# A change to a kernel

A Trainium2 kernel in Tile. Each change is traced through the code before it is run; then its result is given, and at the end why.

## The inputs

From the reference program:

~~~python
D_MODEL = 1024
BATCH = 1
SEQ = 1024
DEPTH = 2
N_A_LAYERS = DEPTH // 2
N_B_LAYERS = DEPTH - N_A_LAYERS
GLA_HEADS = 4
GLA_DK = D_MODEL // 2
GLA_DV = D_MODEL
GLA_HK = GLA_DK // GLA_HEADS
GLA_HV = GLA_DV // GLA_HEADS
GLA_GATE_RANK = 16
GLA_GATE_NORM = 16.0
GLA_CHUNK = 64
DIFF_HEADS = 8
DIFF_HD = D_MODEL // (2 * DIFF_HEADS)
DIFF_VD = 2 * DIFF_HD
DIFF_QK = DIFF_HEADS * 2 * DIFF_HD
DIFF_V = DIFF_HEADS * DIFF_VD
Q_BLOCK = 128
ROPE_THETA = 10000.0
D_FF = 2816
CONV_WIDTH = 3
EPS = 1e-6
kernel_name = 'yoco_gla_diffattn_convffn'
_drawn_inputs = setup_inputs
def setup_inputs(seed: int = 0) -> dict:
    key = jax.random.key(seed)
    ks = jax.random.split(key, 24)
    def nrm(k, shape, scale):
        return jax.random.normal(k, shape, jnp.float32) * scale
    def gain(k, shape):
        return 1.0 + 0.02 * jax.random.normal(k, shape, jnp.float32)
    D = D_MODEL
    return {
        'x': nrm(ks[0], (BATCH, SEQ, D), 1.0),
        'attn_norm_w': gain(ks[1], (DEPTH, D)),
        'ffn_norm_w': gain(ks[2], (DEPTH, D)),
        'gla_w_qkvg': nrm(ks[3], (N_A_LAYERS, D, 2 * GLA_DK + 2 * GLA_DV), D ** -0.5),
        'gla_w_gk1': nrm(ks[4], (N_A_LAYERS, D, GLA_GATE_RANK), D ** -0.5),
        'gla_w_gk2': nrm(ks[5], (N_A_LAYERS, GLA_GATE_RANK, GLA_DK), GLA_GATE_RANK ** -0.5),
        'gla_b_gk': nrm(ks[6], (N_A_LAYERS, GLA_DK), 0.1),
        'gla_onorm_w': gain(ks[7], (N_A_LAYERS, GLA_HV)),
        'gla_w_o': nrm(ks[8], (N_A_LAYERS, GLA_DV, D), GLA_DV ** -0.5),
        'kv_norm_w': gain(ks[9], (D,)),
        'w_kv': nrm(ks[10], (D, DIFF_QK + DIFF_V), D ** -0.5),
        'diff_w_q': nrm(ks[11], (N_B_LAYERS, D, DIFF_QK), D ** -0.5),
        'diff_lambda': nrm(ks[12], (N_B_LAYERS, 4, DIFF_HD), 0.1),
        'diff_subln_w': gain(ks[13], (N_B_LAYERS, DIFF_VD)),
        'diff_w_o': nrm(ks[14], (N_B_LAYERS, DIFF_V, D), DIFF_V ** -0.5),
        'ffn_w_in': nrm(ks[15], (DEPTH, D, 2 * D_FF), D ** -0.5),
        'ffn_conv_w': nrm(ks[16], (DEPTH, CONV_WIDTH, 2 * D_FF), CONV_WIDTH ** -0.5),
        'ffn_conv_b': nrm(ks[17], (DEPTH, 2 * D_FF), 0.02),
        'ffn_w_out': nrm(ks[18], (DEPTH, D_FF, D), D_FF ** -0.5),
        'final_norm_w': gain(ks[19], (D,)),
    }
def setup_inputs(seed=0):
    import zlib
    import numpy as np
    out = dict(_drawn_inputs(seed))
    spreads = {}
    factors = {'ffn_norm_w': 2.716,
     'gla_onorm_w': 3.798,
     'kv_norm_w': 3.954,
     'diff_subln_w': 5.78,
     'final_norm_w': 2.83}
    for name, (base, spread) in spreads.items():
        noise = np.random.default_rng([zlib.crc32(name.encode()), seed]).standard_normal(out[name].shape)
        drawn = base * np.exp(spread * noise) if base else spread * noise
        out[name] = __import__('jax').numpy.asarray(drawn.astype(out[name].dtype))
    for name, factor in factors.items():
        out[name] = (out[name] * factor).astype(out[name].dtype)
    return out
~~~

## The kernel

This version passes the check below. Parts that the changes do not touch are left out, as marked.

~~~python
import math
from collections import deque
from contextlib import ExitStack
import concourse.bass as bass
import concourse.tile as tile
from concourse import mybir
from concourse._compat import with_exitstack
F32 = mybir.dt.float32
F32R = mybir.dt.float32r
BF16 = mybir.dt.bfloat16
AF = mybir.ActivationFunctionType
ALU = mybir.AluOpType
AX = mybir.AxisListType
P = 128
S = 1024
D = 1024
ND = D // P
NB = S // P
HALF = 512
EPS = 1e-6
GH, GK, GV, GR = 4, 128, 256, 16
AH, HD, VD = 8, 64, 128
DFF = 2816
NF = DFF // P
NSLOT = 44
DORD = (0, 4, 1, 5, 2, 6, 3, 7)
T256 = 7
WIN = 4
# ... lines 29 to 35 stand in the diff
LAM_INIT = 0.8 - 0.6 * math.exp(-0.3 * 1)
NEG = -3.0e38
G_ATTN0, G_FFN0, G_FFN1, G_KV, G_ATTN1, G_FINAL = range(6)
@with_exitstack
def trunk(
    ctx: ExitStack,
    tc: tile.TileContext,
    xT: bass.AP,
# ... lines 44 to 50 left out
    w_in: bass.AP,
# ... lines 52 to 64 left out
):
    nc = tc.nc
    PE, ACT, DVE, POOL = nc.tensor, nc.scalar, nc.vector, nc.gpsimd
    const = ctx.enter_context(tc.tile_pool(name="const", bufs=1))
    up = ctx.enter_context(tc.tile_pool(name="up", bufs=NSLOT))
    sm = ctx.enter_context(tc.tile_pool(name="sm", bufs=3))
    pp = ctx.enter_context(tc.tile_pool(name="pp", bufs=8, space=bass.MemoryType.PSUM))
    dram = ctx.enter_context(tc.tile_pool(name="dram", bufs=1, space=bass.MemoryType.DRAM))
    count = [0]
    def uid(s):
        count[0] += 1
        return f"{s}_{count[0]}"
    def U(name, dt=F32):
        return up.tile([P, 1026], dt, tag="u", name=uid(name))[:, 0:1024]
    def rawtile(name):
        return up.tile([P, 1024], F32, tag="raw", name=uid(name), bufs=4)
    def PS(name):
        return pp.tile([P, 512], F32, tag="p", name=uid(name))
    def H(hf):
        return slice(hf * HALF, (hf + 1) * HALF)
    def tt(eng, o, a, b, op):
        eng.tensor_tensor(out=o, in0=a, in1=b, op=op)
    def stt(eng, o, a, s, b, op0, op1):
        eng.scalar_tensor_tensor(out=o, in0=a, scalar=s, in1=b, op0=op0, op1=op1)
    def lo_of(eng, lo, x, hi, scale=1.0):
        stt(eng, lo, x, scale, hi.bitcast(F32), ALU.mult, ALU.subtract)
    ctx.enter_context(tc.manual_schedule(engines={PE.engine, ACT.engine, nc.sync.engine}))
    ACT.preload_act_table_set("natural_log_exp_and_others")
    gains_sb = const.tile([P, 6, ND], F32, name="gains_sb")
    nc.sync.dma_start(gains_sb, gains.rearrange("p (g d) -> p g d", g=6))
    ones = const.tile([P, P], F32, name="ones")
    POOL.memset(ones, 1.0)
    nhalf = const.tile([P, NB], F32, name="nhalf")
    POOL.memset(nhalf, -0.5)
    def gain(g, d):
        return gains_sb[:, g, d:d + 1]
    plan = []
    for c in range(1):
        plan.append((gk1, None))
    for hd in range(GH):
        for j in range(6):
            plan.append((w_gla[hd * 6 + j], None))
# ... lines 107 to 113 stand in the diff
        for j in range(4):
            plan.append((w_v[c * 4 + j], (G_KV, 2 * j, 2)))
    plan_v(0)
    plan_v(1)
    for hh in range(AH):
        plan.append((w_k[hh], (G_KV, 0, 8)))
        plan.append((w_q[hh], (G_ATTN1, 0, 8)))
    for j in range(ND):
# ... lines 122 to 138 stand in the diff
            emit_piece()
# ... lines 140 to 151 stand in the diff
            gi, k0, nk = g
            rv = raw.rearrange("p (k n) -> p k n", k=nk)
            gb = gains_sb[:, gi, k0:k0 + nk].unsqueeze(2).broadcast_to([P, nk, 1024 // nk])
            tt(eng, rv, rv, gb, ALU.mult)
        ACT.activation(hi, raw, AF.Copy)
        if eng is POOL:
            tt(POOL, lo, raw, hi.bitcast(F32), ALU.subtract)
        else:
            lo_of(DVE, lo, raw, hi)
        ready.append((hi, lo))
    def halves(x, name, eng=None):
        t = U(name, F32R)
        ACT.activation(t[:, H(0)], x, AF.Copy)
        if eng is POOL:
            tt(POOL, t[:, H(1)], x, t[:, H(0)].bitcast(F32), ALU.subtract)
# ... lines 167 to 199 stand in the diff
        prefetch(1)
        r = ready.popleft()
        prefetch(AHEAD)
        return r
    def proj_half(w, X, hf, ps=None, ks=range(ND)):
        wh, wl = (t.rearrange("p (k n) -> p k n", k=ND) for t in w)
        o = PS("pf") if ps is None else ps
        for k in ks:
            xh, xl = X[k]
            PE.matmul(o, wh[:, k], xh[:, H(hf)], start=(k == 0), stop=False)
            PE.matmul(o, wl[:, k], xh[:, H(hf)], start=False, stop=False)
            PE.matmul(o, wh[:, k], xl[:, H(hf)], start=False, stop=(k == ND - 1))
        return o
    def proj_F(w, X):
        return [proj_half(w, X, hf) for hf in range(2)]
    def rsqrt_small(y, ssq_ps, n, width, eps=None):
        rsqrt_end(y, width, *rsqrt_begin(ssq_ps, n, width, eps))
    def rsqrt_begin(ssq_ps, n, width, eps=None):
        m = sm.tile([P, NB], F32, tag="rs_m", name=uid("rs_m"))[:, 0:width]
        y0 = sm.tile([P, NB], F32, tag="rs_y", name=uid("rs_y"))[:, 0:width]
        if eps is None:
            DVE.tensor_scalar(out=m, in0=ssq_ps, scalar1=1.0 / n, scalar2=EPS, op0=ALU.mult, op1=ALU.add)
        else:
            stt(DVE, m, ssq_ps, 1.0 / n, eps, ALU.mult, ALU.add)
        tt(POOL, y0, m, nhalf[:, 0:width], ALU.pow)
        return m, y0
    def rsqrt_end(y, width, m, y0):
        t = sm.tile([P, NB], F32, tag="rs_t", name=uid("rs_t"))[:, 0:width]
        tt(DVE, t, m, y0, ALU.mult)
        tt(DVE, t, t, y0, ALU.mult)
        DVE.tensor_scalar(out=t, in0=t, scalar1=-0.5, scalar2=1.5, op0=ALU.mult, op1=ALU.add)
        tt(DVE, y, y0, t, ALU.mult)
    def bcast_rows(col8, sl):
        ps = PS("rb")
        for i, b in enumerate(range(sl.start // P, sl.stop // P)):
            PE.matmul(ps[:, i * P:(i + 1) * P], col8[:, b:b + 1].broadcast_to([P, P]), ident, start=True, stop=True)
        return ps
    def split(x, scale=1.0, eng=DVE):
        xh = U("xh", F32R)
        xl = U("xl", F32R)
        ACT.activation(xh, x, AF.Copy, scale=scale)
        if eng is POOL:
            tt(POOL, xl, x, xh.bitcast(F32), ALU.subtract)
        else:
            lo_of(DVE, xl, x, xh, scale)
        return xh, xl
    class Norm:
        pool_adds = ND - 1
        def __init__(self, g=None, want_split=True):
            self.X, self.n, self.g, self.want = [], 0, g, want_split
        def add(self, x):
            d = self.n
            self.n += 1
            if self.want:
                self.X.append(split(x, scale=1.0 if self.g is None else gain(self.g, d)))
            if d == 0:
                self.acc = U("ssq")
                tt(POOL, self.acc, x, x, ALU.mult)
            else:
                sq = U("sq")
                ACT.activation(sq, x, AF.Square)
                tt(POOL if d < self.pool_adds else DVE, self.acc, self.acc, sq, ALU.add)
        def finish1(self):
            st = PS("st")
            for b in range(NB):
                PE.matmul(st[:, b:b + 1], self.acc[:, b * P:(b + 1) * P], ones[:, 0:1], start=True, stop=True)
            self.rtok = sm.tile([P, NB], F32, tag="rtok", name=uid("rtok"), bufs=2)
            rsqrt_small(self.rtok, st[:, 0:NB], D, NB)
        def finish2(self):
# ... lines 269 to 309 stand in the diff
            self.acc = U("ssq")
            self.rtok = sm.tile([P, NB], F32, tag="rtok", name=uid("rtok"), bufs=2)
            self.rbc = U("rbc")
        def add(self, d, sl, x):
            if sl == H(0) and self.hs is not None:
                nc.sync.dma_start(self.hs[d], x)
            a, x = self.acc[:, sl], x[:, sl]
            if sl not in (H(0), H(1)) or sl.start in self.begun:
                sq = U("sq")[:, 0:sl.stop - sl.start]
                ACT.activation(sq, x, AF.Square)
                tt(DVE, a, a, sq, ALU.add)
            else:
                self.begun.add(sl.start)
                ACT.activation(a, x, AF.Square)
            if self.X[d] is None:
                self.X[d] = (U("xh", F32R), U("xl", F32R)) if self.g is None else U("hg")
            t = self.X[d]
            if self.g is None:
                ACT.activation(t[0][:, sl], x, AF.Copy)
                lo_of(DVE, t[1][:, sl], x, t[0][:, sl])
            else:
                ACT.activation(t[:, sl], x, AF.Copy, scale=gain(self.g, d))
        def finish1(self, sl):
            self.begin(sl)
            self.end(sl)
        def begin(self, sl):
            st = PS("st")
            b0, b1 = sl.start // P, sl.stop // P
            for b in range(b0, b1):
                PE.matmul(st[:, b:b + 1], self.acc[:, b * P:(b + 1) * P], ones[:, 0:1], start=True, stop=True)
            self.rs = rsqrt_begin(st[:, b0:b1], D, b1 - b0)
        def end(self, sl):
            b0, b1 = sl.start // P, sl.stop // P
            rsqrt_end(self.rtok[:, b0:b1], b1 - b0, *self.rs)
        def spread(self, sl):
            ps = bcast_rows(self.rtok, sl)[:, 0:sl.stop - sl.start]
            if self.g is None:
                DVE.tensor_copy(self.rbc[:, sl], ps)
# ... lines 348 to 351 left out
        def finish2(self, sl):
            self.spread(sl)
            if self.g is not None:
                for q in range(sl.start, sl.stop, 256):
                    self.write(slice(q, q + 256), range(ND), (2, 5))
# ... lines 357 to 367 left out
    hs = [[dram.tile([P, S], F32, name=f"hs{l}_{d}") for d in range(ND)] for l in range(2)]
    td = [[dram.tile([P, 7, 2, HALF], F32, name=f"td{l}_{j}") for j in range((NF // 2 + 1) // 2)] for l in range(2)]
    nm = Norm(G_ATTN0)
    X = nm.X
# ... lines 372 to 379 left out
        for hf in range(2):
# ... lines 381 to 389 left out
        for hf in range(2):
# ... lines 391 to 412 left out
    class Decay:
        def __init__(self, hd):
            self.hd = hd
# ... lines 416 to 442 left out
    class Head:
        def __init__(self, hd):
            self.hd = hd
            self.V = [U("v"), U("v")]
            self.W = [U("wg"), U("wg")]
            self.og, self.a, self.ssq = {}, {}, {}
            self.st = None
# ... lines 450 to 482 left out
        def vg(self, n):
            if n == 0:
                self.ws = [take() for _ in range(4)]
            ps = PS("vg")
# ... lines 487 to 522 left out
        def outputs(self, n):
# ... lines 524 to 542 left out
            if i == 0:
                self.ssq[j] = sm.tile([P, NB], F32, tag="ossq", name=uid("ossq"), bufs=2)
# ... lines 545 to 567 left out
    def begin(hd):
        hds[hd] = Head(hd)
# ... lines 570 to 574 left out
        for hf in range(2):
# ... lines 576 to 585 left out
    for hd in range(GH):
# ... lines 587 to 593 left out
        for n in range(NB):
# ... lines 595 to 604 left out
    O = []
    def og_load(k):
        t = rawtile("ogr")
        nc.sync.dma_start(t, od[k // 2][:, k % 2])
        O.append(split(t))
    for k in range(OGP):
        after(GH - 1, 12 - OGP + k, og_load, k)
    def run_side(u):
        for f, a in side.pop(u, ()):
            f(*a)
    for hd in range(GH):
        begin(hd)
        for u in range(12):
            if u < 2:
                hds[hd].q(u)
            elif u < 4:
                hds[hd].k(u - 2)
            else:
                hds[hd].vg(u - 4)
# ... lines 624 to 635 stand in the diff
    prev = hds[GH - 1]
    for e in range(2):
        oh, ol = U("oh", F32R), U("ol", F32R)
        for j in range(2):
            src = prev.og[j][:, H(e)]
# ... lines 641 to 660 stand in the diff
        nonlocal AHEAD
        nonlocal LOADS
        F = nm.f
        FS = ("11", "t2", "21", "t3", "t1", "t4", "22")
        up_tiles = {}
# ... lines 666 to 699 stand in the diff
                for t in ut:
                    POOL.memset(t[:, 0:2], 0.0)
                up_tiles[i] = ut
            w = take()
# ... lines 704 to 711 stand in the diff
                PE.matmul(o, wl, xh, start=False, stop=False)
                PE.matmul(o, wh, xl, start=False, stop=(k == ND // 2 - 1))
            return o
        def conv_0(f, ut):
            c = U("c")
            ACT.activation(c, ut[:, 2:2 + S], AF.Identity, scale=cv[:, l, f, 2:3], bias=cv[:, l, f, 3:4])
            return c
        def conv_1(f, ut, c):
            stt(DVE, c, ut[:, 1:1 + S], cv[:, l, f, 1:2], c, ALU.mult, ALU.add)
            stt(DVE, c, ut[:, 0:S], cv[:, l, f, 0:1], c, ALU.mult, ALU.add)
        ca, cg = {}, {}
        def conv_a(i):
# ... lines 724 to 726 left out
        def conv_g0(i):
            cg[i] = conv_0(NF + i, up_tiles[i][1])
            conv_1(NF + i, up_tiles.pop(i)[1], cg[i])
        def conv_g1(i):
            gt = cg.pop(i)
            ACT.activation(gt, gt, AF.Silu)
            a = ca.pop(i)
            tt(DVE, a, a, gt, ALU.mult)
# ... lines 735 to 738 left out
        def spill_m():
            for dst, src in spills:
                nc.sync.dma_start(dst, src.rearrange("p (n t) -> p n t", n=2) if len(dst.shape) == 3 else src)
            spills.clear()
        def mix(i):
            m, a = ca.pop("m"), ca.pop("a")
            b11, b12, b21, b22 = m[:, H(0)], m[:, H(1)], a[:, H(0)], a[:, H(1)]
# ... lines 746 to 748 left out
            tt(POOL, t[:, H(0)], b12, b11, ALU.subtract)
            tt(POOL, t[:, H(1)], b22, t[:, H(0)], ALU.subtract)
# ... lines 751 to 755 left out
        NJ = NF // 2
        CG = (2, 4, 6, 7, 10)
        SRC = (0, 1, 5, 4, 3, 6, 2)
        E, O, lp, rp, rraw, acc, ht = {}, {}, {}, {}, {}, {}, []
        t1, t2 = {}, {}
# ... lines 761 to 768 left out
        def factors(n, j):
# ... lines 770 to 792 left out
            if j % 2 == 1 or j == NJ - 1:
                del rraw[n, j - j % 2]
        def unit(n, j, d, sl=H(0)):
            if (n, d) not in acc:
                acc[n, d] = PS("out")
            o, w, x = acc[n, d][:, sl], lp[n, j], rp[n, j]
            xh, xl = x[:, sl], x[:, HALF + sl.start:HALF + sl.stop]
            wh, wl = w[:, d * P:(d + 1) * P], w[:, HALF + d * P:HALF + (d + 1) * P]
            cut = n == 6 and l == 1
            PE.matmul(o, wh, xh, start=(j == 0 or cut and j == NJ - LASTF), stop=False)
            PE.matmul(o, wl, xh, start=False, stop=False)
            PE.matmul(o, wh, xl, start=False, stop=(j == NJ - 1 or cut and j == NJ - LASTF - 1))
        def gather(n, d, sl=H(0)):
            o = acc.pop((n, d))
            if n < 2:
                t = (t1, t2)[n]
                if d % 2 == 0:
                    t[d // 2] = U("pt")
                ACT.activation(t[d // 2][:, H(d % 2)], o, AF.Copy)
                return
            h11, h12, h21, h22 = (ht[k][:, H(q)] for k in (d, d + 4) for q in range(2))
            if n == 2:
                p1, p7 = t1[d // 2][:, H(d % 2)], t2[d // 2][:, H(d % 2)]
# ... lines 816 to 821 left out
                if d % 2 == 1:
                    del t1[d // 2], t2[d // 2]
            elif n == 3:
                tt(DVE, h12, o, h12, ALU.add)
                tt(DVE, h22, o, h22, ALU.add)
            elif n == 4:
                tt(DVE, h12, o, h12, ALU.add)
            elif n == 5:
                tt(DVE, h21, o, h21, ALU.add)
            else:
# ... lines 832 to 839 stand in the diff
                        load_w(2 * p - 2)
                    if p in (3, 5):
                        load_r(0, p - 3)
                    if p > 4:
                        factors(0, p - 5)
# ... lines 845 to 857 stand in the diff
        steps = [(n, j) for n in range(7) for j in range(NJ)]
        nl, nf_ = 3, 1
        for g_, (n, j) in enumerate(steps):
            if g_ == CG[0]:
                conv_g1(NF - 2)
            if g_ == CG[1]:
                conv_a(NF - 1)
            if g_ == CG[2]:
                conv_g0(NF - 1)
            if g_ == CG[3]:
                conv_g1(NF - 1)
            if g_ == CG[4]:
                spill_m()
# ... lines 871 to 874 left out
            if 19 <= g_ < 19 + ND:
                t = U("h")
                nc.sync.dma_start(t, hs[l][g_ - 19])
                ht.append(t)
            e = 0 if n < 6 else min(max(j - 1, 0), EX)
            while nl < min(g_ + 4 + e, len(steps) - 1):
                nl += 1
                if steps[nl][1] % 2 == 0:
                    load_r(*steps[nl])
            while nf_ < min(g_ + 2 + e, len(steps) - 1):
                nf_ += 1
                factors(*steps[nf_])
            if n == 4 and j == NJ - 1:
                sink = Late(g, hs[1] if l == 0 else None)
            if n == 6:
                AHEAD, LOADS = 2, 3
                if j > 5:
                    prefetch(min(4, j - 5))
                if j >= NJ - LASTF:
                    continue
            for d in range(4):
                unit(n, j, d)
            del lp[n, j], rp[n, j]
# ... lines 898 to 900 left out
            if l == 1 and n == 6 and j == NJ - LASTF - 1:
                for d in range(4):
                    x = ht[d][:, H(0)]
                    tt(DVE, x, acc.pop((n, d)), x, ALU.add)
            if n == 5 and j < ND:
                sink.add(j, H(1), ht[j])
            if n == 5 and j == ND:
                sink.finish1(H(1))
            if n == 5 and j == ND + 2:
                sink.finish2(H(1))
# ... lines 911 to 913 left out
        for sl in parts:
            for d in range(4):
# ... lines 916 to 918 left out
                if sl.start > 0:
                    (sink.begin, sink.end, sink.spread, lambda sl: None)[d](parts[0])
        lp.clear()
        rp.clear()
        if l == 1:
            sink.write(parts[0], range(4), (0, 1))
            sink.begin(parts[1])
            sink.write(parts[0], range(4, 8), ())
            sink.end(parts[1])
# ... lines 928 to 934 stand in the diff
    sub_sb = const.tile([P, 1], F32, name="sub_sb")
    nc.sync.dma_start(sub_sb, subln)
    maskb = const.tile([P, P], BF16, name="maskb")
    identb = const.tile([P, P], BF16, name="identb")
    DVE.tensor_copy(identb, ident)
    mraw = U("mraw")[:, 0:P]
    nc.sync.dma_start(mraw, maskb_t)
    DVE.tensor_copy(maskb, mraw)
    X = nkv.X
    ls = sm.tile([P, 2], F32, tag="ls", name="ls", bufs=1)
    lj = U("lj")[:, 0:2 * HD].rearrange("p (a d) -> p a d", a=2)
    for j in range(2):
        tt(DVE, lj[:, j], lp[:, 2 * j], lp[:, 2 * j + 1], ALU.mult)
    DVE.tensor_reduce(out=ls, in_=lj, axis=AX.X, op=ALU.add)
    le = sm.tile([P, 2], F32, tag="le", name="le", bufs=1)
    ACT.activation(le, ls, AF.Exp)
    nlam = const.tile([P, 1], F32, name="nlam")
    tt(DVE, nlam, le[:, 1:2], le[:, 0:1], ALU.subtract)
    DVE.tensor_scalar(out=nlam, in0=nlam, scalar1=-LAM_INIT, scalar2=None, op0=ALU.add)
    sub_w = const.tile([P, 1], F32, name="sub_w")
    DVE.tensor_scalar(out=sub_w, in0=sub_sb, scalar1=1.0 - LAM_INIT, scalar2=None, op0=ALU.mult)
    vd = [dram.tile([NB, P, 512], F32, name=f"vd{c}") for c in range(2)]
    kd = [dram.tile([P, S], F32, name=f"kd{i}") for i in range(AH)]
    qd = [dram.tile([P, S], F32, name=f"qd{i}") for i in range(AH)]
    def v_block(c, n, ws):
        vp = PS("vp")
        tk = slice(n * P, (n + 1) * P)
        for k in range(ND):
# ... lines 963 to 965 left out
            PE.matmul(vp, xh[:, tk], wh, start=(k == 0), stop=False)
            PE.matmul(vp, xh[:, tk], wl, start=False, stop=False)
            PE.matmul(vp, xl[:, tk], wh, start=False, stop=(k == ND - 1))
        return vp
    def v_out(c, n, vp):
        vt = U("vt")[:, 0:512]
        ACT.activation(vt, vp, AF.Copy, scale=nkv.rtok[:, n:n + 1])
# ... lines 973 to 1009 left out
    def rope_unit(dst, sc, hf, part):
# ... lines 1011 to 1016 left out
        ps = rp["ps"] = proj_half(rp["w"], X, hf, rp["ps"] if part else None, range(4 * part, 4 * part + 4))
# ... lines 1018 to 1031 left out
    class Attn:
        def __init__(self, hh):
            self.KS, self.q, self.qb = [], [], {}
            self.p, self.ah, self.al, self.sp, self.sq = {}, {}, {}, {}, {}
            self.hh, self.raw, self.vraw = hh, deque(), deque()
        def load(self, j):
# ... lines 1038 to 1041 left out
                r = rawtile("st")
                (self.raw if j < 4 else self.vraw).append(r)
            if j < 4:
                src = (qd, kd)[j // 2][self.hh].rearrange("(a c r) s -> c a r s", a=2, c=2)[j % 2]
# ... lines 1046 to 1068 left out
        def begin(self):
            self.osb = U("osb")
            self.ss = sm.tile([P, NB], F32, tag="ss", name=uid("ss"), bufs=2)
            self.s2 = sm.tile([P, NB], F32, tag="s2", name=uid("s2"), bufs=2)
# ... lines 1073 to 1089 left out
        def weights(self, i):
# ... lines 1091 to 1093 left out
            sums = sm.tile([P, 2, 2], F32, tag="sums", name=uid("sums"))
# ... lines 1095 to 1109 left out
        def combine(self, i):
            L = (i + 1) * P
            es, sums = self.p[i]
# ... lines 1113 to 1119 left out
        def clear(self, p):
            nt = (2 * p + 2 + 3) // 4
            self.ah[p] = [U("ah", F32R) for _ in range(nt)]
            self.al[p] = [U("al", F32R) for _ in range(nt)]
            c0 = ((2 * p + 1) % 4) * 256
            for t in (self.ah[p][-1], self.al[p][-1]):
                POOL.memset(t[:, c0:c0 + P].bitcast(F32), 0.0)
        def turn(self, i):
            p, j = divmod(i, 2)
            a = self.p.pop(i)[0][0]
            for t in range((i + 4) // 4):
# ... lines 1131 to 1135 left out
                src = tp[:, 0:nbk * P].rearrange("p (b q) -> p b q", q=P)
# ... lines 1137 to 1140 left out
        def values(self, p):
# ... lines 1142 to 1150 left out
            sq = sm.tile([P, 256], F32, tag="t256", name=uid("osq"), bufs=T256)
# ... lines 1152 to 1154 left out
        def squares(self, p):
            st = PS("sv")
            sq = self.sq.pop(p)
# ... lines 1158 to 1160 left out
        def norm1(self):
            self.ro = sm.tile([P, NB], F32, tag="ro", name=uid("ro"), bufs=2)
            self.rs = rsqrt_begin(self.ss, VD, NB, self.s2)
        def norm2(self):
            rsqrt_end(self.ro, NB, *self.rs)
        def finish(self):
            for hf in range(2):
                stt(DVE, self.osb[:, H(hf)], self.osb[:, H(hf)], sub_w, bcast_rows(self.ro, H(hf)), ALU.mult, ALU.mult)
    osp = [dram.tile([P, S], F32, name=f"osp{i}") for i in range(AH - 2)]
    h, on, wdo = {}, [], {}
    n1 = Wide(G_FFN1, hs[1])
    def residual(d):
        X[d] = None
        t = U("h")
        nc.sync.dma_start(t, hs[1][d])
# ... lines 1176 to 1181 left out
    def o_split():
        on.append(split(osr.popleft(), eng=OE))
    def wo_unit(g, d, hf, ks=range(4)):
        e, j = divmod(d, 4)
        if (g, j) not in wdo:
            wdo[g, j] = take() + ([None] * 4,)
        wh, wl, ops = wdo[g, j]
        u = e * 2 + hf
        if ops[u] is None:
            ops[u] = PS("dwo")
        o = ops[u]
        sl = H(hf)
        for k in ks:
            wd = slice(k * 2 * P + e * P, k * 2 * P + e * P + P)
            a, b = on[4 * g + k]
            PE.matmul(o, wh[:, wd], a[:, sl], start=(k == 0), stop=False)
            PE.matmul(o, wl[:, wd], a[:, sl], start=False, stop=False)
# ... lines 1199 to 1208 stand in the diff
                on[4 * g:4 * g + 4] = [None] * 4
    steps = AH * NB
    OE = POOL
    KQE, OL, OS, RS, WOB, RE = 48, 47, 49, 49, 51, DVE
    AHEAD, LOADS = 1, 2
    heads = {0: Attn(0)}
# ... lines 1215 to 1218 left out
    for j, (f, *args) in enumerate(kq_units(0) + kq_units(1)):
# ... lines 1220 to 1223 left out
    fill = {s: [] for s in range(-2, steps)}
    def spread(units, s0, s1):
        n = s1 - s0 + 1
# ... lines 1227 to 1233 left out
    spread([(residual, d) for d in DORD], RS, RS + 1)
    spread([(o_load, q) for q in (4, 5)], steps - 4, steps - 3)
    spread([(wo_unit, 0, d, hf) for d in DORD for hf in range(2)], WOB, steps - 1)
    for s in range(-2, steps + 5):
        a, i = divmod(s + 2, NB)
        if a < AH:
            hd = heads[a]
            if i == 0:
                hd.begin()
            hd.scores(i)
        b, j = divmod(s - 1, NB)
        if 0 <= s - 1 < steps and j % 2 == 1:
# ... lines 1246 to 1274 left out
        for f, *args in fill.pop(s, ()):
            f(*args)
        if 0 <= s - 2 < steps:
            b, j = divmod(s - 2, NB)
            if j % 2 == 1:
                heads[b].squares(j // 2)
            if j == NB - 1:
                heads[b].norm1()
        if 0 <= s - 3 < steps:
            b, j = divmod(s - 3, NB)
            if j == NB - 1:
                heads[b].norm2()
        if 0 <= s - 4 < steps:
            b, j = divmod(s - 4, NB)
            if j == NB - 1:
                hd = heads.pop(b)
# ... lines 1291 to 1293 left out
                elif b == AH - 2:
                    last = [split(hd.osb, eng=POOL)]
                else:
                    last.append(split(hd.osb))
        if s == steps - 1:
            AHEAD, LOADS, WENG = 2, 3, DVE
# ... lines 1300 to 1315 stand in the diff
    f = {k: np.asarray(v) for k, v in inputs.items()}
    a = {}
    c = np.ascontiguousarray
    a["xT"] = c(f["x"][0].T.reshape(ND, P, S))
    def pd(v):
        return v.reshape(-1, P).T
    a["gains"] = c(np.concatenate([pd(f["attn_norm_w"][0]), pd(f["ffn_norm_w"][0]), pd(f["ffn_norm_w"][1]),
                                   pd(f["kv_norm_w"]), pd(f["attn_norm_w"][1]), pd(f["final_norm_w"])], axis=1))
    def kt(w, k0=0, nk=ND):
        return w.reshape(ND, P, -1)[k0:k0 + nk].transpose(1, 0, 2).reshape(P, -1)
    g1 = f["gla_w_gk1"][0]
    pad = np.zeros((D, P), np.float32)
    for r in (0, 32, 64):
        pad[:, r:r + GR] = g1
    a["gk1"] = c(kt(pad))
    g2 = f["gla_w_gk2"][0]
    pad = np.zeros((P, GH * GK), np.float32)
    for r in (0, 32, 64, 96):
        pad[r:r + GR] = g2
# ... lines 1335 to 1349 left out
    a["w_in"] = c(np.stack([cols(f["ffn_w_in"][l]) for l in range(2)]))
    cw = np.concatenate([f["ffn_conv_w"], f["ffn_conv_b"][:, None]], axis=1)
    a["conv"] = c(cw.reshape(2, 4, 2 * NF, P).transpose(3, 0, 2, 1).reshape(P, -1))
    a["w_out"] = c(f["ffn_w_out"].reshape(2, NF, P, D))
# ... lines 1354 to 1390 left out
~~~

## The check

Each version is built for the chip and then run in the instruction-level simulator with its race detector on. The run must end, and the outputs must be finite and agree with the reference within bounds. A version can fail by a data race, a semaphore race, a deadlock, NaN or inf, wrong values, a read of memory that it has not written, or a refusal by the build. The simulator fills memory that was never written with NaN and refuses most reads of bytes that still belong to an earlier tile. Tile gives a tile its slot at its first write; tiles of one tag take their slots in the order in which the code first writes them, while other ready work may be reordered; a deadlock over slots is found when the kernel is built. The race detector takes semaphore waits and drains, with what follows from them, as order. Queue order serves between TensorE's matmuls and transposes, except in the row-tile case below; on another engine it does not order a compute instruction's write after an earlier compute instruction's read, whatever the distance. It also counts as data races, when nothing orders them, two engines on one PSUM bank and 32-partition quadrant, reads included; two matmuls from different row tiles of one tiling mode into one bank and quadrant; and two Pool instructions in which different Q7 cores both read or both write the same 16 partitions, the cores being counted from each operand's start partition. A wait on an engine's compute instruction covers its earlier compute instructions. Most reads of SBUF or PSUM bytes last written under another tensor's name are refused, padding included.

## Change 1, to the kernel above

~~~diff
--- before.py
+++ after.py
@@ -29,7 +29,7 @@
 LASTF = 4
 EX = 2
 SK = 1
-PF = (3, 3)
+PF = (4, 4)
 CV = (2, 3, 4, 5)
 VGP = 4
 OGP = 4
@@ -107,7 +107,8 @@
     for d in range(ND):
         plan.append((w_go[DORD[d]], None))
     def plan_ffn(l):
-        for i in range(NF):
+        plan.append((*(w_in[l, q * NF + i] for i in range(2) for q in range(2)), "pair"))
+        for i in range(2, NF):
             plan.append((w_in[l, i], w_in[l, NF + i], "pair"))
     plan_ffn(0)
     def plan_v(c):
@@ -122,17 +123,16 @@
         plan.append((w_do[j], None))
     plan_ffn(1)
     loaded, ready = deque(), deque()
-    nxt, pair, first = [0], [], [True]
+    nxt, pair, held = [0], [], [False]
     LOADS, AHEAD, WENG = 3, 2, DVE
     def emit_load():
-        src, *g = plan[nxt[0]]
+        *srcs, g = plan[nxt[0]]
         nxt[0] += 1
-        raw = rawtile("raw")
-        nc.sync.dma_start(raw, src)
-        if g[-1] == "pair":
-            raw = raw, rawtile("raw")
-            nc.sync.dma_start(raw[1], g[0])
-        loaded.append((raw, g[-1]))
+        raws = []
+        for src in srcs:
+            raws.append(rawtile("raw"))
+            nc.sync.dma_start(raws[-1], src)
+        loaded.append((raws, g))
     def emit_split(eng=None):
         eng = eng or WENG
         if pair:
@@ -140,12 +140,12 @@
             return
         if not loaded:
             emit_load()
-        raw, g = loaded.popleft()
+        raws, g = loaded.popleft()
         if g == "pair":
-            pair.append(pieces(*raw, first[0]))
-            first[0] = False
+            pair.append(pieces(*raws) if len(raws) == 2 else pieces_by_form(raws[0:2], raws[2:4]))
             emit_piece()
             return
+        raw, = raws
         hi = U("wh", F32R)
         lo = U("wl", F32R)
         if g is not None:
@@ -167,33 +167,45 @@
         else:
             lo_of(DVE, t[:, H(1)], x, t[:, H(0)])
         return t
-    def pieces(ra, rg, first):
+    def sums(ra, rg):
         tmp = U("wt")
         a11, a12, a21, a22 = ra[:, H(0)], ra[:, H(1)], rg[:, H(0)], rg[:, H(1)]
         s1, s2 = tmp[:, H(0)], tmp[:, H(1)]
         tt(POOL, s1, a21, a22, ALU.add)
         tt(POOL, s2, s1, a11, ALU.subtract)
         tt(POOL, a21, a11, a21, ALU.subtract)
+        return a11, a12, a21, a22, s1, s2
+    def pieces(ra, rg):
+        a11, a12, s3, a22, s1, s2 = sums(ra, rg)
         yield halves(a11, "wp")
-        if first:
-            yield halves(s1, "wp")
-            yield halves(a12, "wp")
         yield halves(s2, "wp")
         tt(POOL, s2, a12, s2, ALU.subtract)
-        if not first:
-            yield halves(a12, "wp")
-        yield halves(a21, "wp")
-        if not first:
-            yield halves(s1, "wp")
+        yield halves(a12, "wp")
+        yield halves(s3, "wp")
+        yield halves(s1, "wp")
         yield halves(a22, "wp")
         pair.clear()
         yield halves(s2, "wp")
+    def pieces_by_form(*raws):
+        held[0] = True
+        xs = [sums(*r) for r in raws]
+        for q in (0, 1):
+            for x in xs:
+                yield halves(x[q], "wp")
+        for a11, a12, s3, a22, s1, s2 in xs:
+            tt(POOL, a12, a12, s2, ALU.subtract)
+        for q in (1, 4, 5, 2, 3):
+            held[0] = q == 1
+            for x in xs:
+                if q == 3 and x is xs[-1]:
+                    pair.clear()
+                yield halves(x[q], "wp")
     def emit_piece():
         ready.append(next(pair[0]))
     def prefetch(n, eng=None):
         while len(ready) < n and (pair or loaded or nxt[0] < len(plan)):
             emit_split(eng)
-        while nxt[0] < len(plan) and (not loaded if plan[nxt[0]][-1] == "pair" else
+        while nxt[0] < len(plan) and (not loaded and not held[0] if plan[nxt[0]][-1] == "pair" else
                                       len(loaded) + len(ready) < max(n, LOADS)):
             emit_load()
     def take():
@@ -269,41 +281,56 @@
             self.rbc = U("rbc")
             for hf in range(2):
                 DVE.tensor_copy(self.rbc[:, H(hf)], bcast_rows(self.rtok, H(hf)))
-    class Wide(Norm):
-        pool_adds = ND - 1
+    class Wide:
         def __init__(self, g, hs):
-            super().__init__(g, False)
-            self.hs, self.xs, self.later = hs, [], None
+            self.g, self.hs, self.x = g, hs, {}
+            self.acc = U("ssq")
+            self.rtok = sm.tile([P, NB], F32, tag="rtok", name=uid("rtok"), bufs=2)
             self.f = {q: [] for q in ("11", "21", "22", "t1", "t2", "t3", "t4")}
-        def add(self, d, x):
-            nc.sync.dma_start(self.hs[d], x)
-            xs = U("xs")
-            ACT.activation(xs, x, AF.Copy, scale=gain(self.g, d))
-            self.f["11" if d < ND // 2 else "21"].append(halves(xs[:, H(0)], "xp"))
-            self.flush()
-            self.later = d, x, xs
-        def flush(self):
-            if self.later is None:
-                return
-            d, x, xs = self.later
-            self.later = None
-            a, b = xs[:, H(0)], xs[:, H(1)]
-            f = self.f
-            if d < ND // 2:
-                tt(DVE, a, b, a, ALU.subtract)
-                f["t1"].append(halves(a, "xp"))
-                self.xs.append(xs)
+        def add(self, d, hf, x):
+            self.x[d] = x
+            a, b = self.acc[:, H(hf)], x[:, H(hf)]
+            nc.sync.dma_start(self.hs[d][:, H(hf)], b)
+            if d == DORD[0]:
+                ACT.activation(a, b, AF.Square)
             else:
-                t1, b12 = (self.xs[0][:, H(hf)] for hf in range(2))
-                tt(DVE, t1, b, t1, ALU.subtract)
-                tt(POOL, b12, b, b12, ALU.subtract)
-                f["t2"].append(halves(t1, "xp"))
-                tt(DVE, a, a, t1, ALU.subtract)
-                f["t3"].append(halves(b12, "xp", POOL))
-                f["t4"].append(halves(a, "xp"))
-                f["22"].append(halves(b, "xp", POOL))
-                self.xs.pop(0)
-            super().add(x)
+                sq = U("sq")[:, 0:HALF]
+                ACT.activation(sq, b, AF.Square)
+                tt(DVE, a, a, sq, ALU.add)
+        def begin(self, hf):
+            st = PS("st")
+            for b in range(4 * hf, 4 * hf + 4):
+                PE.matmul(st[:, b:b + 1], self.acc[:, b * P:(b + 1) * P], ones[:, 0:1], start=True, stop=True)
+            self.rs = rsqrt_begin(st[:, 4 * hf:4 * hf + 4], D, 4)
+        def end(self, hf):
+            rsqrt_end(self.rtok[:, 4 * hf:4 * hf + 4], 4, *self.rs)
+            self.ps = bcast_rows(self.rtok, H(hf))
+        def scaled(self, d, hf):
+            x = self.x[d][:, H(hf)]
+            stt(DVE, x, x, gain(self.g, d), self.ps, ALU.mult, ALU.mult)
+            return x
+        def factor0(self, d):
+            self.f["11" if d < ND // 2 else "21"].append(halves(self.scaled(d, 0), "xp"))
+        def factors1(self):
+            f, n = self.f, ND // 2
+            a1, a2 = ([self.x[q * n + d][:, H(0)] for d in range(n)] for q in range(2))
+            b2 = [self.scaled(n + d, 1) for d in range(n)]
+            for d in range(n):
+                f["22"].append(halves(b2[d], "xp"))
+            b1 = [self.scaled(d, 1) for d in range(n)]
+            for d in range(n):
+                tt(DVE, a1[d], b1[d], a1[d], ALU.subtract)
+                tt(POOL, b1[d], b2[d], b1[d], ALU.subtract)
+                f["t1"].append(halves(a1[d], "xp"))
+            for d in range(n):
+                tt(DVE, a1[d], b2[d], a1[d], ALU.subtract)
+                f["t2"].append(halves(a1[d], "xp"))
+            for d in range(n):
+                f["t3"].append(halves(b1[d], "xp", POOL))
+            for d in range(n):
+                tt(DVE, a2[d], a2[d], a1[d], ALU.subtract)
+                f["t4"].append(halves(a2[d], "xp"))
+            self.x.clear()
     class Late:
         def __init__(self, g, hs):
             self.g, self.hs, self.X, self.begun, self.ps = g, hs, [None] * ND, set(), {}
@@ -624,12 +651,11 @@
             run_side(12 * hd + u)
     del X
     nf = Wide(G_FFN0, hs[0])
-    wos = [take() for _ in range(2)]
-    pss = [[PS("wo"), PS("wo")] for _ in range(2)]
+    wos = [take() for _ in range(4)]
+    pss = [PS("wo") for _ in range(4)]
     for k in range(ND - 2):
-        for d in range(2):
-            for hf in range(2):
-                proj_half(wos[d], O, hf, pss[d][hf], [k])
+        for d in range(4):
+            proj_half(wos[d], O, 0, pss[d], [k])
         run_side(12 * GH + k)
         if k + OGP < ND - 2:
             og_load(k + OGP)
@@ -641,20 +667,30 @@
             ACT.activation(oh[:, H(j)], src, AF.Copy)
             lo_of(DVE, ol[:, H(j)], src, oh[:, H(j)])
         O.append((oh, ol))
-    for d in range(ND):
-        t = U("h")
-        nc.sync.dma_start(t, xT[DORD[d]])
-        if d >= 2:
-            wos.append(take())
-            pss.append([None, None])
-        if d == ND - 1:
-            prefetch(PF[0])
-        for hf in range(2):
-            ps = proj_half(wos[d], O, hf, pss[d][hf], range(ND - 2 if d < 2 else 0, ND))
+    hx = []
+    for hf in range(2):
+        for d in range(ND):
+            if hf == 0:
+                hx.append(U("h"))
+                nc.sync.dma_start(hx[d], xT[DORD[d]])
+                if d >= 4:
+                    wos.append(take())
+            elif d == ND - 1:
+                prefetch(PF[0])
+            t = hx[d]
+            ps = proj_half(wos[d], O, hf, *((pss[d], range(ND - 2, ND)) if hf == 0 and d < 4 else ()))
             tt(DVE, t[:, H(hf)], ps, t[:, H(hf)], ALU.add)
-        wos[d] = None
-        nf.add(DORD[d], t)
-    del O, wos, pss, t
+            nf.add(DORD[d], hf, t)
+            if hf == 1:
+                wos[d] = None
+                if d == 0:
+                    nf.begin(0)
+                elif d == 1:
+                    nf.end(0)
+                elif d < 6:
+                    nf.factor0(d - 2)
+                    nf.factor0(d + 2)
+    del O, wos, pss, t, hx
     cv = const.tile([P, 2, 2 * NF, 4], F32, name="cv")
     nc.sync.dma_start(cv, conv.rearrange("p (l f c) -> p l f c", l=2, c=4))
     def ffn(l, nm, g):
@@ -666,34 +702,40 @@
         def mid(i, n, o):
             ua, ug = up_tiles[i]
             a1, a2, g1, g2 = (t[:, 2 + q * HALF:2 + (q + 1) * HALF] for t in (ua, ug) for q in range(2))
+            if i < 2:
+                if n == 0:
+                    ACT.activation(g1, o, AF.Copy)
+                elif n == 2:
+                    tt(DVE, a1, o, g1, ALU.add)
+                elif n == 6:
+                    ACT.activation(a2, o, AF.Copy)
+                elif n == 4:
+                    ACT.activation(g2, o, AF.Copy)
+                    tt(DVE, a2, o, a2, ALU.add)
+                elif n == 1:
+                    tt(DVE, g1, o, g1, ALU.add)
+                    tt(POOL, a2, a2, g1, ALU.add)
+                elif n == 3:
+                    tt(DVE, g1, o, g1, ALU.add)
+                    tt(POOL, g2, g2, g1, ALU.add)
+                else:
+                    tt(DVE, g1, o, g1, ALU.add)
+                return
             if n == 0:
                 ACT.activation(a1, o, AF.Copy)
-            elif n == 4 and i == 0:
-                ACT.activation(g2, o, AF.Copy)
             elif n == 1:
                 tt(DVE, a2, o, a1, ALU.add)
-                if i == 0:
-                    POOL.tensor_copy(a1, g1)
             elif n == 2:
-                tt(DVE, g1 if i == 0 else a1, o, a1, ALU.add)
+                tt(DVE, a1, o, a1, ALU.add)
             elif n == 3:
                 tt(DVE, g1, o, a2, ALU.add)
-                if i == 0:
-                    tt(DVE, a2, a2, g2, ALU.add)
-                    tt(DVE, g2, g2, g1, ALU.add)
             elif n == 4:
                 tt(DVE, g2, o, g1, ALU.add)
                 tt(DVE, a2, o, a2, ALU.add)
             elif n == 5:
                 tt(DVE, g1, o, g1, ALU.add)
-                if i > 0:
-                    tt(POOL, ug[:, 2:2 + S], ug[:, 2:2 + S], nm.rbc, ALU.mult)
             else:
                 tt(DVE, a2, o, a2, ALU.add)
-                if i == 0:
-                    nm.finish2()
-                    tt(POOL, ug[:, 2:2 + S], ug[:, 2:2 + S], nm.rbc, ALU.mult)
-                tt(POOL, ua[:, 2:2 + S], ua[:, 2:2 + S], nm.rbc, ALU.mult)
         def product(i, n):
             if n == 0:
                 ut = [up.tile([P, 1026], F32, tag="u", name=uid("u")) for _ in range(2)]
@@ -704,8 +746,6 @@
             o = PS("pf")
             fs = F[FS[n]]
             for k in range(ND // 2):
-                if (i, n, k) == (0, 3, SK):
-                    nm.finish1()
                 wh, wl = w[:, k * P:(k + 1) * P], w[:, HALF + k * P:HALF + (k + 1) * P]
                 xh, xl = fs[k][:, H(0)], fs[k][:, H(1)]
                 PE.matmul(o, wh, xh, start=(k == 0), stop=False)
@@ -832,8 +872,15 @@
                 tt(DVE, h11[:, sl], o[:, sl], h11[:, sl], ALU.add)
                 sink.add(d, sl, ht[d])
         AHEAD = WIN
-        for i in range(NF):
-            for p, n in enumerate(range(7) if i else (0, 4, 2, 1, 3, 5, 6)):
+        for k, (n, i) in enumerate((n, i) for n in (0, 2, 6, 4, 1, 3, 5) for i in range(2)):
+            mid(i, n, product(i, n))
+            if k == 0:
+                nm.begin(1)
+            if k == 1:
+                nm.end(1)
+                nm.factors1()
+        for i in range(2, NF):
+            for p, n in enumerate(range(7)):
                 if i == NF - 1:
                     AHEAD, LOADS = min(WIN, 6 - p), 0
                     if p > 0:
@@ -845,13 +892,14 @@
                 mid(i, n, product(i, n))
                 if i == NF - 1:
                     del F[FS[n]]
-                if i == 0 and n == 4:
-                    nm.flush()
-                if i > 0 and p == CV[0]:
+                if i == 2:
+                    (conv_a, conv_g0, conv_g1, conv_a, conv_g0, conv_g1, lambda i: spill_m())[p](p // 3)
+                    continue
+                if p == CV[0]:
                     conv_a(i - 1)
-                if i > 0 and p == CV[1]:
+                if p == CV[1]:
                     conv_g0(i - 1)
-                if 0 < i < NF - 1 and p == CV[2]:
+                if i < NF - 1 and p == CV[2]:
                     conv_g1(i - 1)
                 if p == CV[3]:
                     spill_m()
@@ -928,7 +976,6 @@
             sink.finish2(parts[1])
         return sink
     nkv = ffn(0, nf, None)
-    first[0] = True
     AHEAD = 2
     lp = U("lp")[:, 0:4 * HD].rearrange("p (a d) -> p a d", a=4)
     nc.sync.dma_start(lp, lam_p.rearrange("p (a d) -> p a d", a=4))
@@ -1199,10 +1246,11 @@
             PE.matmul(o, wh[:, wd], b[:, sl], start=False, stop=(k == 3))
         if 3 not in ks:
             return
+        ops[u] = None
         tt(DVE, h[d][:, sl], o, h[d][:, sl], ALU.add)
+        if g == 1:
+            n1.add(d, hf, h[d])
         if hf == 1:
-            if g == 1:
-                n1.add(d, h.pop(d))
             if e == 1:
                 del wdo[g, j]
             if d == ND - 1:
@@ -1300,16 +1348,24 @@
             o_split()
             o_split()
             on.append(last[0])
-        if s >= steps:
-            for hf in range(2):
-                if s < steps + 3:
-                    wo_unit(1, DORD[s - steps], hf, range(3))
+        if steps <= s < steps + 3:
+            for d in DORD[2 * (s - steps):2 * (s - steps) + 2]:
+                wo_unit(1, d, 0, range(3))
     on.append(last[1])
-    for d in DORD:
-        if d == DORD[-1]:
-            prefetch(PF[1])
-        for hf in range(2):
-            wo_unit(1, d, hf, range(3 if d in DORD[:3] else 0, 4))
+    for hf in range(2):
+        for u, d in enumerate(DORD):
+            if hf == 1 and u == ND - 1:
+                prefetch(PF[1])
+            wo_unit(1, d, hf, range(3 if hf == 0 and u < 6 else 0, 4))
+            if hf == 1:
+                if u == 0:
+                    n1.begin(0)
+                elif u == 1:
+                    n1.end(0)
+                elif u < 6:
+                    n1.factor0(u - 2)
+                    n1.factor0(u + 2)
+    h.clear()
     ffn(1, n1, G_FINAL)
 def _layout(inputs):
     import numpy as np
~~~

### Trace

1. Hunks, in order.
   - `PF` goes from 3 to 4.
   - `plan_ffn` puts four `w_in` blocks in one first entry.
   - `emit_load`/`emit_split` handle a list of `raw` tiles (tag `raw`, 4 slots).
   - `pieces` is cut into `sums`, `pieces` and `pieces_by_form`; `held` gates loads.
   - `Wide` is rewritten: half-wise `add`, `begin`/`end`, `scaled`, `factor0`, `factors1` (tags `u`, `rtok`, `rs_*`, PSUM `p`).
   - The GLA output projection runs `hf` outside `d`, with 4 open banks and eight kept `wos`.
   - `mid` gets an `i < 2` branch, and the `nm.rbc` multiplies go.
   - The first two FFN blocks run interleaved in order (0,2,6,4,1,3,5); `i == 2` carries two convs.
   - `first[0] = True` goes.
   - `wo_unit` and the attention tail run by halves.

2. Do pieces and products still pair up? `FS` gives n=0 "11", 2 "21", 6 "22", 4 "t1", 1 "t2", 3 "t3", 5 "t4". The ordinary `pieces` order gives n=0 a11, 1 s2, 2 a12, 3 s3, 4 s1, 5 a22, 6 a12-s2. `pieces_by_form` yields a11, a12, then (after `tt(POOL, a12, a12, s2, ALU.subtract)`) a12-s2, s1, s2, s3, a22, each for block 0 then block 1. The products run n=0,2,6,4,1,3,5 with `i` inside. All 14 takes match. The subtraction sits after both a12 yields, and Tile orders it behind their reads.

3. Does the new `mid` compute the same sums? With p_n the products, the ordinary branch ends with a1=p0+p2, a2=p0+p1+p4+p6, g2=p0+p1+p3+p4, g1=p0+p1+p3+p5. The new order gives:
   - n0 g1=p0; n2 a1=p2+p0; n6 a2=p6; n4 g2=p4, a2=p4+p6;
   - n1 g1=p0+p1, and a2 adds it;
   - n3 g1 adds p3, and g2 adds g1;
   - n5 g1 adds p5.

   Each quarter is written before it is read. The POOL adds touch only SBUF, as the Trainium skill's PSUM page requires of GpSimd. Values agree.

4. Does `Wide` give the same factors? With a1, b1 the halves for d<4 and a2, b2 for d>=4: t1=b1-a1, then `tt(DVE, a1[d], b2[d], a1[d], ...)` gives t2=b2-t1, t3=b2-b1, t4=a2-t2. The removed code formed the same four. `b1[d]` is overwritten after t1 has read it, and "22" reads an unchanged `b2`. Normalisation now comes before the product, through `scaled`; so removing `nm.rbc` afterwards is consistent. `hs` is stored before `scaled` overwrites `x`, a tracked write after read. In `stt`, only `self.ps` is PSUM, so the one-PSUM-input rule for VectorE holds.

5. Is everything written before use? `factor0` runs at d=2..5 of the second half on indices 0..3 and 4..7, when all first halves exist; appends are in order. `acc` starts by a Square at `DORD[0]` in each half. `begin(0)` follows all first-half adds, and `begin(1)` all second-half ones. `rtok` columns 0-3 and 4-7 are written by the matching `end` before `bcast_rows`. `ut[:, 0:2]` still gets its memset at n=0. Nothing is read unwritten.

6. Can `raw` (4 slots) lock up? The quad takes all four: ra0, rg0, ra1, rg1. Its load needs `loaded` empty, thus the last preceding weight popped; that split does not depend on the quad. `held[0] = True` is set at the first piece, inside `emit_split`, before the load loop of `prefetch` tests it. It becomes False when the first s1 piece is made. By then every read of ra0 and ra1 is written in the code; only s3 and a22 in rg0, rg1 remain, and s1, s2 live in `wt`. Block 2 needs two slots, which the free pool then has. Block 3 loads after block 2 is popped, following `pair.clear()`, with rg0 and rg1 about to end. No wait runs back from those last reads to the new DMA.

7. Can `u` (44 slots) lock up in the output projection? `O` holds 16, eight `wos` 16, `hx` 8, `acc` 1: 41. If AHEAD is still 2, take d=6 starts the quad: two `wt` and one `wp`, so 44 with `hx[7]`; take d=7 wants a second `wp`, the 45th. ACT stands there. What frees a slot? PE does `hf=0, d=7`, then `hf=1, d=0`, which ends `wos[0]`: two slots. Those matmuls need weights and `O` already made, and PSUM banks freed by DVE adds, neither behind that ACT copy. `begin(0)`, which needs the later `sq`, comes after these matmuls on PE. Then 42+`wp`+`sq` = 44. From d=2, two `xp` come as two weight tiles go. Tight, but it drains. Changes of AHEAD in omitted lines are not visible.

8. And at the FFN start? `x` 8, `xp` 8, `ut` 4, `wt` 2, `wp` 4: 26. "22", t1, t2 add 12: 38. Each t3 then lets one `x` go, likewise each t4, so the peak is about 39. At `i == 2`: 28 factors, 6 `ut`, 5 `wp`, 1 or 2 `wt`, up to 41, and each conv adds one tile and ends one; `rbc` is gone. This fits, with the unseen `mix` lines resting on fewer tiles than the block-2 peak.

9. PSUM: the first projection opens 4 banks, as before. The tail opens 2, 4, 6 banks over three steps, again six, as two halves of three were. `finish` takes the remaining two. `self.ps` is one bank held through d=5, beside running projections, and its DVE readers wait on nothing from later PE work. `ops[u] = None` stands before the DVE add, which still uses `o`. Each (d, hf) is finished once.

10. Remaining order: `wdo[g, j]` is deleted at hf=1, e=1, after e=0 in `DORD`; `on` is cleared at d=7, the last one. At `i == 2` the tuple calls conv_a, conv_g0, conv_g1 for 0, then for 1, then `spill_m`; `i == 3` resumes with `conv_a(2)`. `nm.flush`, `finish1`, `finish2` and `first` have no printed caller left for `Wide`.

11. Weighing: algebra, pairing and first writes agree, and Tile makes the semaphores. The riskiest new access is the second `wp` at 45 tiles of 44, closed by PE's `hf=1, d=0` matmuls, the last reads of `wos[0]`, which wait on nothing behind it. The forecast is a pass, with residual doubt over slots in omitted lines.

Verdict before the run: it passes the check (chance of passing: 80 in 100).

### Result

The version passed the check. It also gave the right result on a Trainium2 chip.

## Why change 1 passed

A near version deadlocked:

~~~text
DeadlockException: Deadlock detected!
Tile raw_572_3095 (needed by I-3096, InstDMACopy from kernel.py::134) is waiting for a slot of tag 'raw' of pool 'up' (bufs=4); all of that tag's slots are held by raw_562_3044, raw_563_3046, raw_564_3048, raw_565_3050.
If the tiles on a line above must be live at the same time, raise bufs= for their tag or give some of them another tag.
  line 1440, in kernel: with tile.TileContext(nc) as tc:
~~~

From that version to this one:

~~~diff
--- before.py
+++ after.py
@@ -124,5 +124,5 @@
     plan_ffn(1)
     loaded, ready = deque(), deque()
-    nxt, pair = [0], []
+    nxt, pair, held = [0], [], [False]
     LOADS, AHEAD, WENG = 3, 2, DVE
     def emit_load():
@@ -188,4 +188,5 @@
         yield halves(s2, "wp")
     def pieces_by_form(*raws):
+        held[0] = True
         xs = [sums(*r) for r in raws]
         for q in (0, 1):
@@ -195,4 +196,5 @@
             tt(POOL, a12, a12, s2, ALU.subtract)
         for q in (1, 4, 5, 2, 3):
+            held[0] = q == 1
             for x in xs:
                 if q == 3 and x is xs[-1]:
@@ -204,5 +206,5 @@
         while len(ready) < n and (pair or loaded or nxt[0] < len(plan)):
             emit_split(eng)
-        while nxt[0] < len(plan) and (not loaded if plan[nxt[0]][-1] == "pair" else
+        while nxt[0] < len(plan) and (not loaded and not held[0] if plan[nxt[0]][-1] == "pair" else
                                       len(loaded) + len(ready) < max(n, LOADS)):
             emit_load()
~~~

The riskiest place is tag `raw`, with `bufs=4`. The first `plan_ffn` entry now holds four blocks, and `emit_load` gives each a `rawtile`, so the quad fills the tag. Once `emit_split` pops it, `loaded` is empty.

In the near version, `not loaded` alone then lets `prefetch` write block 2's DMA at the quad's first piece. The message shows that state: `raw_572_3095`, needed by an InstDMACopy, waits while `raw_562_3044` to `raw_565_3050` hold all four slots. These are likely the quad and the next pair's first tile. The message does not print the rest of the cycle. Likely, the waiting DMA holds up later sync DMAs, sync being listed in `tc.manual_schedule`, and the quad's later pieces depend on that work.

This version sets `held[0] = True` as `pieces_by_form` starts, and the load test needs `not held[0]`. `held[0] = q == 1` turns False only when the loop reaches q=4. By then a11, a12 and a12-s2 have been written out for both blocks, so every read of the two `ra` tiles stands earlier in the code. Only s3 and a22, in the `rg` tiles, remain, and s1, s2 live in `wt`. Block 2's two tiles get the two `ra` slots. The rule, a tile needs a free slot at its first write, comes from the check's text and the message.

The trace in hindsight. Step 6 decided it, and rightly: it found `held`, the four slots and the two freed `ra` tiles.

Step 8 is false at "Each t3 then lets one `x` go" and "about 39". Each `x` of the first four is still read by `tt(DVE, a2[d], a2[d], a1[d], ALU.subtract)` in the t4 loop, since `a1[d]` is its first half, and the other four hold `a2`. So none ends in the t3 loop. From the step's own 38, the four t3 tiles make 42, and the first t4 at most 43, still within 44.

Step 8 on `mix` and step 7 on AHEAD rested on left-out lines; the pass settles both slot doubts for this version, and the chip result shows its values are right there.

To carry over. When a change makes one prefetch entry fill every slot of a tag, check that the next load of that tag is written only after the last reads of enough of those tiles stand earlier in the code.
